# A change to a kernel

A Trainium2 kernel in Tile for eight cores. Each change is traced through the code before it is run; then its result is given, and at the end why.

## The inputs

From the reference program:

~~~python
D_MODEL = 1024
BATCH = 1
SEQ = 2048
DEPTH = 1
PLE_DIM = 256
D_MIX_SSD = D_MODEL
D_MIX_CONV = D_MODEL
D_MIX = D_MIX_SSD + D_MIX_CONV
SSD_HEAD_DIM = 64
SSD_HEADS = D_MIX_SSD // SSD_HEAD_DIM
SSD_GROUPS = 2
HEADS_PER_GROUP = SSD_HEADS // SSD_GROUPS
D_STATE = 64
SSD_CONV_W = 4
CHUNK = 128
SSD_CONV_DIM = D_MIX_SSD + 2 * SSD_GROUPS * D_STATE
SC_CONV_W = 3
IN_SPLITS = [SSD_CONV_DIM, SSD_HEADS, D_MIX_SSD, D_MIX_CONV, D_MIX_CONV, D_MIX_CONV, D_MIX_CONV]
IN_COLS = sum(IN_SPLITS)
EPS = 1e-6
kernel_name = "hybrid_ssd_shortconv_parallel_heads"
_drawn_inputs = setup_float32
def setup_float32(seed: int = 0) -> dict:
    key = jax.random.key(0)
    ks = jax.random.split(key, 16)
    f32 = jnp.float32
    x = jax.random.normal(ks[0], (BATCH, SEQ, D_MODEL), f32)
    p = jax.random.normal(ks[1], (DEPTH, BATCH, SEQ, PLE_DIM), f32)
    norm_pre = 1.0 + 0.05 * jax.random.normal(ks[2], (DEPTH, D_MODEL), f32)
    norm_post = 1.0 + 0.05 * jax.random.normal(ks[3], (DEPTH, D_MODEL), f32)
    w_in = jax.random.normal(ks[4], (DEPTH, D_MODEL, IN_COLS), f32) * D_MODEL ** -0.5
    ssd_conv_w = jax.random.normal(ks[5], (DEPTH, SSD_CONV_W, SSD_CONV_DIM), f32) * SSD_CONV_W ** -0.5
    ssd_conv_b = 0.02 * jax.random.normal(ks[6], (DEPTH, SSD_CONV_DIM), f32)
    dt0 = jnp.exp(jax.random.uniform(ks[7], (DEPTH, SSD_HEADS), f32,
                                     math.log(1e-3), math.log(1e-1)))
    dt_bias = dt0 + jnp.log(-jnp.expm1(-dt0))
    a_log = jnp.log(jax.random.uniform(ks[8], (DEPTH, SSD_HEADS), f32, 1.0, 16.0))
    d_skip = 1.0 + 0.05 * jax.random.normal(ks[9], (DEPTH, SSD_HEADS), f32)
    ssd_norm = 1.0 + 0.05 * jax.random.normal(ks[10], (DEPTH, D_MIX_SSD), f32)
    sc_conv_w = jax.random.normal(ks[11], (DEPTH, SC_CONV_W, D_MIX_CONV), f32) * SC_CONV_W ** -0.5
    w_out = jax.random.normal(ks[12], (DEPTH, D_MIX, D_MODEL), f32) * D_MIX ** -0.5
    w_ple_gate = jax.random.normal(ks[13], (DEPTH, D_MODEL, D_MODEL), f32) * D_MODEL ** -0.5
    w_ple_proj = jax.random.normal(ks[14], (DEPTH, PLE_DIM, D_MODEL), f32) * (0.5 * PLE_DIM ** -0.5)
    return {"x": x, "p": p, "norm_pre": norm_pre, "norm_post": norm_post, "w_in": w_in,
            "ssd_conv_w": ssd_conv_w, "ssd_conv_b": ssd_conv_b, "dt_bias": dt_bias,
            "a_log": a_log, "d_skip": d_skip, "ssd_norm": ssd_norm, "sc_conv_w": sc_conv_w,
            "w_out": w_out, "w_ple_gate": w_ple_gate, "w_ple_proj": w_ple_proj}
def setup_float32(seed=0):
    import zlib
    import numpy as np
    out = dict(_drawn_inputs(seed))
    spreads = {}
    factors = {'ssd_conv_b': 3.442}
    for name, (base, spread) in spreads.items():
        noise = np.random.default_rng([zlib.crc32(name.encode()), seed]).standard_normal(out[name].shape)
        drawn = base * np.exp(spread * noise) if base else spread * noise
        out[name] = __import__('jax').numpy.asarray(drawn.astype(out[name].dtype))
    for name, factor in factors.items():
        out[name] = (out[name] * factor).astype(out[name].dtype)
    return out
def setup_inputs():
    return {k: jnp.asarray(v).astype(jnp.bfloat16) for k, v in setup_float32(0).items()}
~~~

## The kernel

This version passes the check below.

~~~python
import numpy as np
import concourse.bass as bass
import concourse.tile as tile
from concourse import mybir
from concourse.libnrt import PhysicalAddress, get_fabric, logical_to_physical_core_id
_CORES = 8
BF = mybir.dt.bfloat16
F32 = mybir.dt.float32
ACTF = mybir.ActivationFunctionType
ALU = mybir.AluOpType
L = 256
HALO = 4
LX = L + HALO
D = 1024
KT = D // 128
EPS = 1e-6
C_XS, C_B, C_C, C_DT, C_Z, C_H, C_SB, C_SC, C_ZS = 0, 1024, 1152, 1280, 1296, 2320, 3344, 4368, 5392
def input_shard_spec():
    eight = ("core_a", "core_b", "hbm")
    return {"p": (None, None, eight, None)}
def kernel(tc: tile.TileContext, ins: dict, outs: list) -> None:
    nc = tc.nc
    V, A, G, PE, SP = nc.vector, nc.scalar, nc.gpsimd, nc.tensor, nc.sync
    groups = [list(range(_CORES))]
    out = outs[0]
    x_in = ins["x"][0]
    p_in = ins["p"][0, 0]
    w_in = ins["w_in"][0].rearrange("(k p) c -> p k c", p=128)
    w_out = ins["w_out"][0].rearrange("(k p) c -> p k c", p=128)
    w_gate = ins["w_ple_gate"][0].rearrange("(k p) c -> p k c", p=128)
    w_proj = ins["w_ple_proj"][0].rearrange("(k p) c -> p k c", p=128)
    sel = np.zeros((48, 16, 128), np.float32)
    sel2 = np.zeros((48, 8, 128), np.float32)
    for h in range(16):
        for base in (0, 32):
            sel[base + h, h, :] = 1.0
            sel2[base + h, h % 8, 64 * (h // 8):64 * (h // 8) + 64] = 1.0
    import ml_dtypes
    bf = ml_dtypes.bfloat16
    sel_d = nc.inline_tensor(np.concatenate([sel.reshape(48, -1), sel2.reshape(48, -1)], 1).astype(bf), name="selc")
    tri = (np.arange(128)[None, :] >= np.arange(128)[:, None]).astype(np.float32)
    cb_np = np.concatenate([tri, np.eye(128, dtype=np.float32), np.full((128, 128), 1.0 / 512, np.float32)], 1)
    cbf_d = nc.inline_tensor(cb_np.astype(bf), name="cbfc")
    pid_sp = nc.sync.partition_id()
    pid_v = nc.vector.partition_id()
    from contextlib import ExitStack
    with ExitStack() as es:
        pool = es.enter_context(tc.sbuf_pool(name="main", bufs=1))
        wpool = es.enter_context(tc.sbuf_pool(name="wst", bufs=8))
        work = es.enter_context(tc.sbuf_pool(name="work", bufs=3))
        pj = es.enter_context(tc.psum_pool(name="pj", bufs=4))
        tp = es.enter_context(tc.psum_pool(name="tp", bufs=2))
        sp = es.enter_context(tc.psum_pool(name="sp", bufs=2))
        ET = mybir.EngineType
        es.enter_context(tc.manual_schedule(engines={ET.PE, ET.Activation, ET.DVE}))
        xt = pool.tile([128, 2, D], BF, name="xt")
        xh = pool.tile([HALO, D], BF, name="xh")
        for c in range(2):
            SP.dma_start(out=xt[:, c, :], in_=x_in[bass.ds(pid_sp * L + c * 128, 128), :])
        SP.dma_start(out=xh[:], in_=x_in[bass.ds((pid_sp * L + (2048 - HALO)) % 2048, HALO), :])
        cbf = pool.tile([128, 384], BF, name="cbf")
        A.dma_start(out=cbf[:], in_=cbf_d[:, :])
        triu, identb, ones512 = cbf[:, 0:128], cbf[:, 128:256], cbf[:, 256:384]
        rowv = lambda name: ins[name][0].rearrange("(t p) -> t p", p=128)
        kv = lambda name: ins[name][0].rearrange("k (t p) -> (k t) p", p=128)
        pn = pool.tile([8, 128], BF, name="pn")
        A.dma_start(out=pn[:], in_=rowv("norm_pre"))
        hb = pool.tile([16, 2], BF, name="hb")
        A.dma_start(out=hb[:, 0:1], in_=ins["dt_bias"][0].rearrange("(h o) -> h o", o=1))
        A.dma_start(out=hb[:, 1:2], in_=ins["a_log"][0].rearrange("(h o) -> h o", o=1))
        praw = pool.tile([50, 128], BF, name="praw")
        A.dma_start(out=praw[0:40, :], in_=kv("ssd_conv_w"))
        A.dma_start(out=praw[40:50, :], in_=rowv("ssd_conv_b"))
        selt = pool.tile([48, 24, 128], BF, name="selt")
        A.dma_start(out=selt[:], in_=sel_d[:, :].rearrange("k (h m) -> k h m", m=128))
        praw2 = pool.tile([40, 128], BF, name="praw2")
        dsk = pool.tile([40, 2], BF, name="dsk")
        G.dma_start(out=praw2[0:8, :], in_=rowv("ssd_norm"))
        G.dma_start(out=praw2[8:32, :], in_=kv("sc_conv_w"))
        G.dma_start(out=dsk[32:40, :], in_=ins["d_skip"][0].rearrange("(t q) -> t q", q=2))
        pt = pool.tile([128, 2, 256], BF, name="pt")
        npost = pool.tile([128, D], BF, name="npost")
        G.dma_start(out=pt[:], in_=p_in.rearrange("(c p) d -> p c d", p=128))
        G.dma_start(out=npost[:], in_=ins["norm_post"][0].partition_broadcast(128))
        def wload(c0, n, name):
            t = wpool.tile([128, KT, 512], BF, name=name, tag="w")
            SP.dma_start(out=t[:, :, 0:n], in_=w_in[:, :, c0:c0 + n])
            return t
        def wload4(src, i, name):
            t = wpool.tile([128, 4, D], BF, name=name, tag="w")
            SP.dma_start(out=t[:], in_=src[:, 4 * i:4 * i + 4, :])
            return t
        wB = wload(C_B, 272, "wB")
        wxs, wz = [None, None], [None, None]
        for i in range(2):
            wxs[i] = wload(C_XS + 512 * i, 512, "wxs")
            wz[i] = wload(C_Z + 512 * i, 512, "wz")
        wh, wc, wb, wzs = ([None, None] for _ in range(4))
        def sc_loads(i):
            wh[i] = wload(C_H + 512 * i, 512, "wh")
            wc[i] = wload(C_SC + 512 * i, 512, "wc")
            wb[i] = wload(C_SB + 512 * i, 512, "wb")
            wzs[i] = wload(C_ZS + 512 * i, 512, "wzs")
        sc_loads(0)
        warm = pool.tile([128, D], BF, name="warm", tag="xdd")
        nhalf = pool.tile([128, 1], F32, name="nhalf")
        hmask = pool.tile([HALO, 8], F32, name="hmask")
        onesf = pool.tile([16, 128], F32, name="onesf")
        epst = pool.tile([128, 1], F32, name="epst")
        identf = pool.tile([128, 128], F32, name="identf")
        TR = pool.tile([80, L], F32, name="TR")
        cs2 = pool.tile([48, L], BF, name="cs2")
        V.memset(warm[:], 0.0)
        G.memset(nhalf[:], -0.5)
        V.memset(hmask[:], 1.0)
        V.memset(hmask[:, 0:1], 0.0)
        V.memset(onesf[:], 1.0)
        V.memset(epst[:], EPS)
        V.memset(TR[:], 0.0)
        V.memset(cs2[:], 0.0)
        wps = pj.tile([128, 512], F32, name="warm_ps", tag="pj")
        for i in range(14):
            PE.matmul(out=wps[:], lhsT=warm[:, 0:128], rhs=warm[:, 0:512], start=True, stop=True)
        par0 = pool.tile([128, 8], F32, name="par0")
        npre_b = par0[:]
        pp_ps = sp.tile([128, 8], BF, name="pp_ps", tag="sp")
        PE.transpose(out=pp_ps[:], in_=pn[:], identity=identb[0:8, 0:8])
        hbf = pool.tile([16, 4], F32, name="hbf")
        V.tensor_copy(out=hbf[:, 0:2], in_=hb[:])
        A.activation(out=hbf[:, 2:3], in_=hbf[:, 1:2], func=ACTF.Exp)
        xnT = pool.tile([128, KT, LX], BF, name="xnT")
        zs = pool.tile([128, 8, L], BF, name="zs")
        st = pool.tile([128, 16], F32, name="st")
        xn = pool.tile([128, 2, D], BF, name="xn", tag="xn")
        xhn = xh
        def rstd_of(dst, src, n):
            V.tensor_scalar(out=dst, in0=src, scalar1=1.0 / n, scalar2=EPS, op0=ALU.mult, op1=ALU.add)
            G.tensor_tensor(out=dst, in0=dst, in1=nhalf[0:dst.shape[0], :], op=ALU.pow)
        A.activation(out=xn[:, 0, :], in_=xt[:, 0, :], func=ACTF.Square, accum_out=st[:, 0:1])
        V.scalar_tensor_tensor(out=xn[:, 1, :], in0=xt[:, 1, :], scalar=1.0, in1=xt[:, 1, :], op0=ALU.mult, op1=ALU.mult, accum_out=st[:, 1:2])
        rstd_of(st[:, 3:4], st[:, 0:1], D)
        V.tensor_copy(out=par0[:], in_=pp_ps[:])
        rstd_of(st[:, 4:5], st[:, 1:2], D)
        A.activation(out=zs[0:HALO, 0:4, :].rearrange("p a b -> p (a b)"), in_=xh[:], func=ACTF.Square, accum_out=st[0:HALO, 2:3])
        tps = []
        for c in range(2):
            V.tensor_scalar(out=xn[:, c, :], in0=xt[:, c, :], scalar1=st[:, 3 + c:4 + c], scalar2=None, op0=ALU.mult)
            pr = []
            for h, pl in enumerate((tp, sp)):
                ps = pl.tile([128, 4, 128], BF, name="xT_ps", tag="tp" if h == 0 else "sp")
                for k in range(4):
                    PE.transpose(out=ps[:, k, :], in_=xn[:, c, (4 * h + k) * 128:(4 * h + k + 1) * 128], identity=identb)
                pr.append(ps)
            tps.append(pr)
        rstd_of(st[0:HALO, 5:6], st[0:HALO, 2:3], D)
        V.tensor_copy(out=identf[:], in_=identb)
        for c in range(2):
            o = HALO + c * 128
            V.tensor_tensor(out=xnT[:, 0:4, o:o + 128], in0=tps[c][0][:],
                            in1=npre_b[:, 0:4].unsqueeze(2).to_broadcast([128, 4, 128]), op=ALU.mult)
            for k in range(4, KT):
                A.activation(out=xnT[:, k, o:o + 128], in_=tps[c][1][:, k - 4, :], func=ACTF.Copy, scale=npre_b[:, k:k + 1])
        V.tensor_scalar(out=xhn[:], in0=xh[:], scalar1=st[0:HALO, 5:6], scalar2=hmask[0:HALO, bass.ds(pid_v, 1)], op0=ALU.mult, op1=ALU.mult)
        def proj(w, co, m, halo=True, name="pj"):
            ps = pj.tile([128, 512], F32, name=name, tag="pj")
            n0 = 0 if halo else HALO
            for k in range(KT):
                PE.matmul(out=ps[0:m, n0:LX], lhsT=w[:, k, co:co + m], rhs=xnT[:, k, n0:LX], start=(k == 0), stop=(k == KT - 1))
            return ps
        dtp = proj(wB, 256, 16, halo=False, name="dt_ps")
        psh = sp.tile([128, KT, HALO], BF, name="xh_ps", tag="sp")
        for k in range(KT):
            PE.transpose(out=psh[:, k, :], in_=xhn[:, k * 128:(k + 1) * 128], identity=identb[0:HALO, 0:HALO])
        V.tensor_tensor(out=xnT[:, :, 0:HALO], in0=psh[:], in1=npre_b.unsqueeze(2).to_broadcast([128, KT, HALO]), op=ALU.mult)
        par = pool.tile([128, 90], F32, name="par")
        pp2 = sp.tile([128, 50], BF, name="pp2", tag="sp")
        PE.transpose(out=pp2[:], in_=praw[:], identity=identb[0:50, 0:50])
        V.tensor_copy(out=par[:, 0:50], in_=pp2[:])
        cw = lambda k, t: par[:, k * 10 + t:k * 10 + t + 1]
        cbias = lambda t: par[:, 40 + t:41 + t]
        ssn = lambda t: par[:, 50 + t:51 + t]
        scw = lambda k, t: par[:, 58 + k * 8 + t:59 + k * 8 + t]
        dskp = lambda t: par[:, 82 + t:83 + t]
        xsT = pool.tile([128, 8, L], BF, name="xsT")
        BT = pool.tile([128, L], BF, name="BT")
        CT = pool.tile([128, L], BF, name="CT")
        def conv_copy(ps, t):
            acc = work.tile([128, L], F32, name="cacc", tag="cacc", bufs=3)
            A.activation(out=acc[:], in_=ps[:, HALO:LX], func=ACTF.Copy, scale=cw(3, t))
            return acc
        def conv_taps(ps, acc, t):
            for k in (2, 1, 0):
                sh = 3 - k
                V.scalar_tensor_tensor(out=acc[:], in0=ps[:, HALO - sh:LX - sh], scalar=cw(k, t), in1=acc[:], op0=ALU.mult, op1=ALU.add)
        def conv_silu(acc, t, dst):
            A.activation(out=dst, in_=acc[:], func=ACTF.Silu, bias=cbias(t))
        psB = proj(wB, 0, 128)
        A.activation(out=TR[0:16, :], in_=dtp[0:16, HALO:LX], func=ACTF.Softplus, bias=hbf[:, 0:1])
        A.preload_act_table_set("natural_log_exp_and_others")
        adt = pool.tile([16, L], F32, name="adt")
        V.tensor_scalar(out=adt[:], in0=TR[0:16, :], scalar1=hbf[:, 2:3], scalar2=-1.0, op0=ALU.mult, op1=ALU.mult)
        cs = pool.tile([16, L], F32, name="cs")
        ds = pool.tile([16, L], F32, name="ds")
        accB = conv_copy(psB, 8)
        for c in range(2):
            sl = slice(c * 128, (c + 1) * 128)
            V.tensor_tensor_scan(out=cs[:, sl], data0=onesf[:], data1=adt[:, sl], initial=0.0, op0=ALU.mult, op1=ALU.add)
            A.activation(out=ds[:, sl], in_=cs[:, sl], func=ACTF.Exp, scale=-1.0, bias=cs[:, c * 128 + 127:c * 128 + 128])
        V.tensor_copy(out=cs2[0:16, :], in_=cs[:])
        V.tensor_tensor(out=cs2[32:48, :], in0=cs[:], in1=cs2[0:16, :], op=ALU.subtract)
        V.tensor_copy(out=TR[64:80, :], in_=cs[:])
        psC = proj(wB, 128, 128)
        accC = conv_copy(psC, 9)
        conv_taps(psB, accB, 8)
        V.tensor_tensor(out=TR[32:48, :], in0=ds[:], in1=TR[0:16, :], op=ALU.mult)
        conv_taps(psC, accC, 9)
        px = [None] * 8
        acx = [None] * 8
        projx = lambda t: proj(wxs[t // 4], (t % 4) * 128, 128)
        px[0] = projx(0)
        ecs = pool.tile([128, 8, L], BF, name="ecs")
        Dt = pool.tile([128, 2, 8], F32, name="Dt")
        for jp in range(4):
            ps = sp.tile([128, 2, L], F32, name="ecs_ps", tag="sp")
            for q in range(2):
                PE.matmul(out=ps[:, q, :], lhsT=selt[:, 16 + 2 * jp + q, :], rhs=cs2[:], start=True, stop=True)
            A.activation(out=ecs[:, 2 * jp:2 * jp + 2, :], in_=ps[:], func=ACTF.Exp)
            A.activation(out=Dt[:, :, 2 * jp:2 * jp + 2], in_=ps[:].rearrange("p q (c l) -> p c q l", c=2)[:, :, :, 127], func=ACTF.Exp)
            if jp == 1:
                px[1] = projx(1)
        acx[0] = conv_copy(px[0], 0)
        TS = pool.tile([128, 2, 80], F32, name="TS")
        tsp = tp.tile([128, 2, 80], F32, name="tsp", tag="tp")
        for c in range(2):
            PE.transpose(out=tsp[:, c, :], in_=TR[:, c * 128:(c + 1) * 128], identity=identf[0:80, 0:80])
        V.tensor_copy(out=TS[:], in_=tsp[:])
        conv_silu(accB, 8, BT[:])
        conv_silu(accC, 9, CT[:])
        conv_taps(px[0], acx[0], 0)
        snd = pool.tile([128, 528], BF, name="snd")
        V.tensor_tensor(out=snd[:, 512:528].bitcast(F32), in0=Dt[:, 0], in1=Dt[:, 1], op=ALU.mult)
        diff = pool.tile([128, 2, 16, 128], F32, name="diff", tag="d16")
        E = pool.tile([128, 2, 16, 128], BF, name="E")
        cbm = pool.tile([128, 2, 2, 128], BF, name="cbm")
        Bs = pool.tile([128, 2, 128], BF, name="Bs")
        dps = [None] * 8
        def dmm(hp):
            dps[hp] = sp.tile([128, 2, L], F32, name="cs_ps", tag="sp")
            for q in range(2):
                PE.matmul(out=dps[hp][:, q, :], lhsT=selt[:, 2 * hp + q, :], rhs=cs2[:], start=True, stop=True)
        def diff_v(h):
            for c in range(2):
                V.tensor_scalar(out=diff[:, c, h, :], in0=dps[h // 2][:, h % 2, c * 128:(c + 1) * 128],
                                scalar1=TS[:, c, 64 + h:65 + h], scalar2=0.0, op0=ALU.subtract, op1=ALU.min)
        def diff_a(h):
            for c in range(2):
                A.activation(out=diff[:, c, h, :], in_=dps[h // 2][:, h % 2, c * 128:(c + 1) * 128],
                             func=ACTF.Relu, scale=-1.0, bias=TS[:, c, 64 + h:65 + h])
        def zt(t):
            ps = proj(wz[t // 4], (t % 4) * 128, 128, halo=False)
            A.activation(out=zs[:, t, :], in_=ps[:, HALO:LX], func=ACTF.Silu)
        def cbt():
            for g in range(2):
                ps = tp.tile([128, 2, 128], F32, name="cb_ps", tag="tp")
                for c in range(2):
                    sl = slice(c * 128, (c + 1) * 128)
                    PE.matmul(out=ps[:, c, :], lhsT=BT[64 * g:64 * g + 64, sl], rhs=CT[64 * g:64 * g + 64, sl], start=True, stop=True)
                V.tensor_tensor(out=cbm[:, g], in0=ps[:], in1=triu.unsqueeze(1).to_broadcast([128, 2, 128]), op=ALU.mult)
            bps = tp.tile([128, 2, 128], BF, name="b_ps", tag="tp")
            for c in range(2):
                PE.transpose(out=bps[:, c, :], in_=BT[:, c * 128:(c + 1) * 128], identity=identb)
            V.tensor_copy(out=Bs[:], in_=bps[:])
        def diff_pair(hp):
            for h in (2 * hp, 2 * hp + 1):
                if hp % 2 == 0:
                    diff_v(h)
                else:
                    diff_a(h)
        for t in range(1, 8):
            if t > 1:
                px[t] = projx(t)
            acx[t] = conv_copy(px[t], t)
            conv_silu(acx[t - 1], t - 1, xsT[:, t - 1, :])
            conv_taps(px[t], acx[t], t)
            dmm(t - 1)
            zt(t - 1)
            diff_pair(t - 1)
            if t == 2:
                cbt()
        conv_silu(acx[7], 7, xsT[:, 7, :])
        dmm(7)
        zt(7)
        diff_pair(7)
        V.tensor_copy(out=praw2[32:40, :].rearrange("t (q j) -> t q j", q=2),
                      in_=dsk[32:40, :].unsqueeze(2).to_broadcast([8, 2, 64]))
        pp3 = sp.tile([128, 40], BF, name="pp3", tag="sp")
        PE.transpose(out=pp3[:], in_=praw2[:], identity=identb[0:40, 0:40])
        V.tensor_copy(out=par[:, 50:90], in_=pp3[:])
        xd = pool.tile([128, 2, 16, 64], BF, name="xd", tag="xd")
        xdd = pool.tile([128, 2, 16, 64], BF, name="xdd", tag="xdd")
        xps = []
        def xst(c):
            ps = tp.tile([128, 16, 64], BF, name="xs_ps", tag="tp")
            for t in range(8):
                PE.transpose(out=ps[:, 2 * t:2 * t + 2, :].rearrange("p q j -> p (q j)"), in_=xsT[:, t, c * 128:(c + 1) * 128], identity=identb)
            V.tensor_tensor(out=xdd[:, c], in0=ps[:], in1=TS[:, c, 32:48].unsqueeze(2).to_broadcast([128, 16, 64]), op=ALU.mult)
            xps.append(ps)
        ymix = pool.tile([128, 16, L], BF, name="ymix")
        def sc_h(t):
            i, q = t // 4, t % 4
            hps = proj(wh[i], q * 128, 128)
            hs = work.tile([128, LX], BF, name="hs", tag="hs")
            A.activation(out=hs[:], in_=hps[:, 0:LX], func=ACTF.Copy)
            return hs
        def sc_c(t, hs):
            i, q = t // 4, t % 4
            cps = proj(wc[i], q * 128, 128)
            u = work.tile([128, LX], BF, name="u", tag="u")
            V.tensor_tensor(out=u[:], in0=cps[:, 0:LX], in1=hs[:], op=ALU.mult)
            va = work.tile([128, L], F32, name="va", tag="f1")
            A.activation(out=va[:], in_=u[:, HALO:LX], func=ACTF.Copy, scale=scw(2, t))
            for k in (1, 0):
                sh = 2 - k
                V.scalar_tensor_tensor(out=va[:], in0=u[:, HALO - sh:LX - sh], scalar=scw(k, t), in1=va[:], op0=ALU.mult, op1=ALU.add)
            return va
        def sc_b(t, va):
            i, q = t // 4, t % 4
            bps_ = proj(wb[i], q * 128, 128, halo=False)
            vb = work.tile([128, L], BF, name="vb", tag="vb")
            V.tensor_tensor(out=vb[:], in0=bps_[:, HALO:LX], in1=va[:], op=ALU.mult)
            return vb
        def sc_z(t, vb):
            i, q = t // 4, t % 4
            zps = proj(wzs[i], q * 128, 128, halo=False)
            zz = work.tile([128, L], BF, name="zz", tag="zz")
            A.activation(out=zz[:], in_=zps[:, HALO:LX], func=ACTF.Silu)
            V.tensor_tensor(out=ymix[:, 8 + t, :], in0=vb[:], in1=zz[:], op=ALU.mult)
        def sc(t):
            sc_z(t, sc_b(t, sc_c(t, sc_h(t))))
        hs0 = sc_h(0)
        xst(0)
        va0 = sc_c(0, hs0)
        xst(1)
        vb0 = sc_b(0, va0)
        S = []
        for c in range(2):
            sps = sp.tile([128, 8, 64], F32, name="st_ps", tag="sp")
            for g in range(2):
                PE.matmul(out=sps[64 * g:64 * g + 64], lhsT=Bs[:, c, 64 * g:64 * g + 64], rhs=xdd[:, c, 8 * g:8 * g + 8, :], start=True, stop=True)
            S.append(sps)
        S0 = pool.tile([128, 8, 64], F32, name="S0")
        A.activation(out=S0[:], in_=S[0][:], func=ACTF.Copy)
        s1 = pool.tile([128, 8, 64], F32, name="s1")
        V.tensor_tensor(out=s1[:], in0=S0[:], in1=Dt[:, 1].unsqueeze(2).to_broadcast([128, 8, 64]), op=ALU.mult)
        V.tensor_tensor(out=snd[:, 0:512].rearrange("p (j q) -> p j q", j=8), in0=s1[:], in1=S[1][:], op=ALU.add)
        R = pool.tile([128, _CORES, 528], BF, name="R")
        with tc.collective(replica_groups=groups, shared_outs=[R[:]], sems=1) as cc:
            (recv,) = cc.sems
            inc = cc.remote_dma_broadcast_einops(R[:], snd[:], remote_sem=recv, repeat="R p f -> S p R f")
            cc.wait_inc(recv, inc, acquire=[R[:]])
        sc_z(0, vb0)
        for c in range(2):
            V.tensor_tensor(out=xd[:, c], in0=xps[c][:], in1=TS[:, c, 0:16].unsqueeze(2).to_broadcast([128, 16, 64]), op=ALU.mult)
        dv = diff[:].rearrange("p c (h o q) l -> p c h o (q l)", o=2, q=2)
        Ev = E[:].rearrange("p c (h o q) l -> p c h o (q l)", o=2, q=2)
        hs1 = sc_h(1)
        A.preload_act_table_set("natural_log_exp_and_others")
        for o in range(2):
            for c in range(2):
                A.activation(out=Ev[:, c, :, o, :], in_=dv[:, c, :, o, :], func=ACTF.Exp, scale=1.0 - 2.0 * o)
        va1 = sc_c(1, hs1)
        vb1 = sc_b(1, va1)
        sc_z(1, vb1)
        sc_loads(1)
        def mm_(c, g):
            V.tensor_tensor(out=E[:, c, 8 * g:8 * g + 8, :], in0=E[:, c, 8 * g:8 * g + 8, :],
                            in1=cbm[:, g, c, :].unsqueeze(1).to_broadcast([128, 8, 128]), op=ALU.mult)
        mm_(0, 0)
        mm_(0, 1)
        sc(2)
        mm_(1, 0)
        mm_(1, 1)
        sc(3)
        V.tensor_tensor(out=ecs[:], in0=ecs[:], in1=CT[:].unsqueeze(1).to_broadcast([128, 8, L]), op=ALU.mult)
        wp = pool.tile([128, 2, D], BF, name="wp")
        SP.dma_start(out=wp[:], in_=w_proj)
        wo = [None] * 4
        for i in (2, 3, 0, 1):
            wo[i] = wload4(w_out, i, "wo")
        wg = [wload4(w_gate, i, "wg") for i in range(2)]
        Pall = pool.tile([128, _CORES, 8, 64], F32, name="Pall", tag="d16")
        G.memset(Pall[:, 0], 0.0)
        Rs = lambda r: R[:, r, 0:512].rearrange("p (j q) -> p j q", j=8)
        G.tensor_copy(out=Pall[:, 1], in_=Rs(0))
        for r in range(1, 7):
            G.tensor_tensor(out=Pall[:, r + 1], in0=Pall[:, r], in1=R[:, r, 512:528].bitcast(F32).unsqueeze(2).to_broadcast([128, 8, 64]), op=ALU.mult)
            G.tensor_tensor(out=Pall[:, r + 1], in0=Pall[:, r + 1], in1=Rs(r), op=ALU.add)
        sc(4)
        sc(5)
        prev = pool.tile([128, 2, 8, 64], BF, name="prev")
        pf = pool.tile([128, 8, 64], F32, name="pf")
        V.tensor_copy(out=pf[:], in_=Pall[:, bass.ds(pid_v, 1)].rearrange("p o j q -> p (o j) q"))
        V.tensor_copy(out=prev[:, 0], in_=pf[:])
        V.tensor_tensor(out=pf[:], in0=pf[:], in1=Dt[:, 0].unsqueeze(2).to_broadcast([128, 8, 64]), op=ALU.mult)
        V.tensor_tensor(out=prev[:, 1], in0=pf[:], in1=S0[:], op=ALU.add)
        yz = pool.tile([128, 8, L], BF, name="yz", tag="xdd")
        sq = pool.tile([128, 8, L], BF, name="sq", tag="xn")
        def ybank(b):
            ps = sp.tile([128, 2, L], F32, name="y_ps", tag="sp")
            for tt in range(2):
                for q in range(2):
                    h = 2 * (2 * b + tt) + q
                    for c in range(2):
                        PE.matmul(out=ps[64 * q:64 * q + 64, tt, c * 128:(c + 1) * 128], lhsT=xd[:, c, h, :], rhs=E[:, c, h, :],
                                  start=(tt == 0 and c == 0), stop=False, skip_group_check=True)
            for tt in range(2):
                for q in range(2):
                    h = 2 * (2 * b + tt) + q
                    g, j = h // 8, h % 8
                    for c in range(2):
                        PE.matmul(out=ps[64 * q:64 * q + 64, tt, c * 128:(c + 1) * 128], lhsT=prev[64 * g:64 * g + 64, c, j, :],
                                  rhs=ecs[64 * g:64 * g + 64, j, c * 128:(c + 1) * 128], start=False, stop=True, skip_group_check=True)
            for tt in range(2):
                t = 2 * b + tt
                yt = work.tile([128, L], F32, name="yt", tag="f1")
                V.scalar_tensor_tensor(out=yt[:], in0=xsT[:, t, :], scalar=dskp(t), in1=ps[:, tt, :], op0=ALU.mult, op1=ALU.add)
                V.tensor_tensor(out=yz[:, t, :], in0=yt[:], in1=zs[:, t, :], op=ALU.mult)
                A.activation(out=sq[:, t, :], in_=yz[:, t, :], func=ACTF.Square)
        hs6 = sc_h(6)
        ybank(0)
        va6 = sc_c(6, hs6)
        vb6 = sc_b(6, va6)
        ybank(1)
        sc_z(6, vb6)
        hs7 = sc_h(7)
        ybank(2)
        va7 = sc_c(7, hs7)
        vb7 = sc_b(7, va7)
        ybank(3)
        sc_z(7, vb7)
        pT = pool.tile([128, 2, L], BF, name="pT")
        pps = tp.tile([128, 2, L], BF, name="pT_ps", tag="tp")
        for c in range(2):
            for k in range(2):
                PE.transpose(out=pps[:, k, c * 128:(c + 1) * 128], in_=pt[:, c, k * 128:(k + 1) * 128], identity=identb)
        V.tensor_copy(out=pT[:], in_=pps[:])
        rs = pool.tile([128, 2, L], F32, name="rs")
        ssp = sp.tile([128, 2, L], F32, name="ss_ps", tag="sp")
        A.preload_act_table_set("natural_log_exp_and_others")
        mix = [[None, None], [None, None]]
        def mixk(c, n, ks):
            if mix[c][n] is None:
                mix[c][n] = pj.tile([128, 512], F32, name="mix_ps", tag="pj")
            for k in ks:
                PE.matmul(out=mix[c][n][:], lhsT=ymix[:, k, c * 128:(c + 1) * 128], rhs=wo[k // 4][:, k % 4, n * 512:(n + 1) * 512], start=(k == 8), stop=(k == 7))
        SCK, SSK = range(8, 16), range(0, 8)
        ple = pool.tile([128, 2, D], BF, name="ple")
        def plet(c, n):
            ps = tp.tile([128, 512], F32, name="ple_ps", tag="tp")
            for k in range(2):
                PE.matmul(out=ps[:], lhsT=pT[:, k, c * 128:(c + 1) * 128], rhs=wp[:, k, n * 512:(n + 1) * 512], start=(k == 0), stop=(k == 1))
            A.activation(out=ple[:, c, n * 512:(n + 1) * 512], in_=ps[:], func=ACTF.Copy, scale=0.5)
        mixk(0, 0, range(8, 15))
        for g in range(2):
            for i in range(4):
                PE.matmul(out=ssp[:, g, :], lhsT=ones512, rhs=sq[:, 4 * g + i, :], start=(i == 0), stop=(i == 3))
        A.activation(out=rs[:], in_=ssp[:], func=ACTF.Ln, bias=epst[:])
        A.activation(out=rs[:], in_=rs[:], func=ACTF.Exp, scale=-0.5)
        for g in range(2):
            for i in range(4):
                t = 4 * g + i
                V.scalar_tensor_tensor(out=ymix[:, t, :], in0=yz[:, t, :], scalar=ssn(t), in1=rs[:, g, :], op0=ALU.mult, op1=ALU.mult)
        mixk(0, 0, [15])
        mixk(0, 1, SCK)
        plet(0, 0)
        plet(0, 1)
        mixk(1, 0, SCK)
        plet(1, 0)
        plet(1, 1)
        mixk(1, 1, SCK)
        x2 = pool.tile([128, 2, D], BF, name="x2", tag="xd")
        x2T = pool.tile([128, 2, KT, 128], BF, name="x2T")
        st2 = pool.tile([128, 2, 4], F32, name="st2")
        junk = pool.tile([128, D], BF, name="junk", tag="xdd")
        every = [[wpool.tile([128, _CORES - 1, 512], BF, name=f"ev{c}{n}", tag="w") for n in range(2)] for c in range(2)]
        ov = out[0].rearrange("(r c p) d -> c p r d", c=2, p=128)
        def post(c):
            V.tensor_tensor(out=st2[:, c, 2:3], in0=st2[:, c, 0:1], in1=st2[:, c, 1:2], op=ALU.add)
            rstd_of(st2[:, c, 3:4], st2[:, c, 2:3], D)
            for n in range(2):
                ps = tp.tile([128, 4, 128], BF, name="x2T_ps", tag="tp")
                sl = slice(n * 512, (n + 1) * 512)
                t1 = work.tile([128, 512], F32, name="t1", tag="t1", bufs=2)
                V.scalar_tensor_tensor(out=t1[:], in0=mix[c][n][:], scalar=st2[:, c, 3:4], in1=npost[:, sl], op0=ALU.mult, op1=ALU.mult)
                V.tensor_tensor(out=x2[:, c, sl], in0=t1[:], in1=xt[:, c, sl], op=ALU.add)
                for k in range(4 * n, 4 * n + 4):
                    PE.transpose(out=ps[:, k - 4 * n, :], in_=x2[:, c, k * 128:(k + 1) * 128], identity=identb)
                A.activation(out=x2T[:, c, 4 * n:4 * n + 4, :], in_=ps[:], func=ACTF.Copy)
        def gate(c, n, cc):
            sl = slice(n * 512, (n + 1) * 512)
            ps = pj.tile([128, 512], F32, name="g_ps", tag="pj")
            for k in range(KT):
                PE.matmul(out=ps[:], lhsT=x2T[:, c, k, :], rhs=wg[k // 4][:, k % 4, sl], start=(k == 0), stop=(k == KT - 1))
            th = work.tile([128, 512], BF, name="th", tag="th", bufs=2)
            A.activation(out=th[:], in_=ps[:], func=ACTF.Tanh, scale=0.5)
            return th
        def emit(c, n, th, cc):
            sl = slice(n * 512, (n + 1) * 512)
            o1 = work.tile([128, 512], BF, name="o1", tag="o1", bufs=2)
            V.scalar_tensor_tensor(out=o1[:], in0=th[:], scalar=1.0, in1=ple[:, c, sl], op0=ALU.add, op1=ALU.mult)
            ot = work.tile([128, 512], BF, name="ot", tag="ot", bufs=4)
            V.tensor_tensor(out=ot[:], in0=o1[:], in1=x2[:, c, sl], op=ALU.add)
            SP.dma_start(out=ov[c, :, 0, sl], in_=ot[:])
            ev, sem = every[c][n], cc.sems[2 * c + n]
            for arm in tc.SwitchCoreId(engines=[mybir.EngineType.Pool, mybir.EngineType.SP], n=128):
                r = arm.logical % _CORES
                at = [PhysicalAddress.from_phys(logical_to_physical_core_id(arm.logical - r + q)) for q in range(_CORES)]
                root = at[0]
                mask = lambda q: get_fabric().get_dma_mask(at[q].rid, int(at[q].se_id), root.rid, int(root.se_id))
                if r == 0:
                    cc.wait_entry_barrier(synchronizes=[ev[:]])
                    cc.wait_inc(sem, sum(mask(q).bit_count() for q in range(1, _CORES)), acquire=[ev[:]])
                    SP.dma_start(out=ov[c, :, 1:, sl], in_=ev[:])
                else:
                    cc.remote_dma(ev[:, r - 1, :], ot[:], remote_sem=sem, pid=root.pnc, routing_id=root.rid, dma_engine_mask=mask(r))
        with tc.collective(replica_groups=groups, shared_outs=[every[c][n][:] for c in range(2) for n in range(2)], sems=4) as cc:
            for n in range(2):
                mixk(0, n, SSK)
                A.activation(out=junk[:, n * 512:(n + 1) * 512], in_=mix[0][n][:], func=ACTF.Square, accum_out=st2[:, 0, n:n + 1])
            for n in range(2):
                mixk(1, n, SSK)
            post(0)
            for n in range(2):
                A.activation(out=junk[:, n * 512:(n + 1) * 512], in_=mix[1][n][:], func=ACTF.Square, accum_out=st2[:, 1, n:n + 1])
            th0 = gate(0, 0, cc)
            th1 = gate(0, 1, cc)
            post(1)
            emit(0, 0, th0, cc)
            emit(0, 1, th1, cc)
            th0 = gate(1, 0, cc)
            emit(1, 0, th0, cc)
            th1 = gate(1, 1, cc)
            emit(1, 1, th1, cc)
~~~

## The check

Each version is built for the chip and then run in the instruction-level simulator with its race detector on. The run must end, and the outputs must be finite and agree with the reference within bounds. A version can fail by a data race, a semaphore race, a deadlock, NaN or inf, wrong values, a read of memory that it has not written, or a refusal by the build. The simulator fills memory that was never written with NaN and refuses most reads of bytes that still belong to an earlier tile. Tile gives a tile its slot at its first write; tiles of one tag take their slots in the order in which the code first writes them, while other ready work may be reordered; a deadlock over slots is found when the kernel is built. The race detector takes semaphore waits and drains, with what follows from them, as order. Queue order serves between TensorE's matmuls and transposes, except in the row-tile case below; on another engine it does not order a compute instruction's write after an earlier compute instruction's read, whatever the distance. It also counts as data races, when nothing orders them, two engines on one PSUM bank and 32-partition quadrant, reads included; two matmuls from different row tiles of one tiling mode into one bank and quadrant; and two Pool instructions in which different Q7 cores both read or both write the same 16 partitions, the cores being counted from each operand's start partition. A wait on an engine's compute instruction covers its earlier compute instructions. Most reads of SBUF or PSUM bytes last written under another tensor's name are refused, padding included.

## Change 1, to the kernel above

~~~diff
--- before.py
+++ after.py
@@ -260,16 +260,17 @@
             ps = proj(wz[t // 4], (t % 4) * 128, 128, halo=False)
             A.activation(out=zs[:, t, :], in_=ps[:, HALO:LX], func=ACTF.Silu)
         def cbt():
-            for g in range(2):
-                ps = tp.tile([128, 2, 128], F32, name="cb_ps", tag="tp")
-                for c in range(2):
-                    sl = slice(c * 128, (c + 1) * 128)
-                    PE.matmul(out=ps[:, c, :], lhsT=BT[64 * g:64 * g + 64, sl], rhs=CT[64 * g:64 * g + 64, sl], start=True, stop=True)
-                V.tensor_tensor(out=cbm[:, g], in0=ps[:], in1=triu.unsqueeze(1).to_broadcast([128, 2, 128]), op=ALU.mult)
+            ps = tp.tile([128, 2, 2, 128], F32, name="cb_ps", tag="tp")
             bps = tp.tile([128, 2, 128], BF, name="b_ps", tag="tp")
             for c in range(2):
                 PE.transpose(out=bps[:, c, :], in_=BT[:, c * 128:(c + 1) * 128], identity=identb)
+            for g in range(2):
+                for c in range(2):
+                    sl = slice(c * 128, (c + 1) * 128)
+                    PE.matmul(out=ps[:, g, c, :], lhsT=BT[64 * g:64 * g + 64, sl], rhs=CT[64 * g:64 * g + 64, sl], start=True, stop=True)
             V.tensor_copy(out=Bs[:], in_=bps[:])
+            V.tensor_tensor(out=cbm[:].rearrange("p g c l -> p (g c) l"), in0=ps[:].rearrange("p g c l -> p (g c) l"),
+                            in1=triu.unsqueeze(1).to_broadcast([128, 4, 128]), op=ALU.mult)
         def diff_pair(hp):
             for h in (2 * hp, 2 * hp + 1):
                 if hp % 2 == 0:
@@ -365,19 +366,25 @@
         Ev = E[:].rearrange("p c (h o q) l -> p c h o (q l)", o=2, q=2)
         hs1 = sc_h(1)
         A.preload_act_table_set("natural_log_exp_and_others")
-        for o in range(2):
-            for c in range(2):
-                A.activation(out=Ev[:, c, :, o, :], in_=dv[:, c, :, o, :], func=ACTF.Exp, scale=1.0 - 2.0 * o)
+        def e_exp(o, c):
+            A.activation(out=Ev[:, c, :, o, :], in_=dv[:, c, :, o, :], func=ACTF.Exp, scale=1.0 - 2.0 * o)
+        e_exp(0, 0)
         va1 = sc_c(1, hs1)
+        e_exp(1, 0)
         vb1 = sc_b(1, va1)
+        hs2 = sc_h(2)
+        e_exp(0, 1)
+        va2 = sc_c(2, hs2)
+        e_exp(1, 1)
         sc_z(1, vb1)
+        vb2 = sc_b(2, va2)
         sc_loads(1)
         def mm_(c, g):
             V.tensor_tensor(out=E[:, c, 8 * g:8 * g + 8, :], in0=E[:, c, 8 * g:8 * g + 8, :],
                             in1=cbm[:, g, c, :].unsqueeze(1).to_broadcast([128, 8, 128]), op=ALU.mult)
         mm_(0, 0)
         mm_(0, 1)
-        sc(2)
+        sc_z(2, vb2)
         mm_(1, 0)
         mm_(1, 1)
         sc(3)
@@ -482,7 +489,9 @@
         x2T = pool.tile([128, 2, KT, 128], BF, name="x2T")
         st2 = pool.tile([128, 2, 4], F32, name="st2")
         junk = pool.tile([128, D], BF, name="junk", tag="xdd")
-        every = [[wpool.tile([128, _CORES - 1, 512], BF, name=f"ev{c}{n}", tag="w") for n in range(2)] for c in range(2)]
+        evt = [wpool.tile([128, _CORES - 1, 512], BF, name=f"ev{i}", tag="w") for i in range(4)]
+        ev3 = evt[3][:].rearrange("p r (h d) -> p h r d", h=2)
+        every = [evt[0][:], evt[1][:], evt[2][:], ev3[:, 0], ev3[:, 1]]
         ov = out[0].rearrange("(r c p) d -> c p r d", c=2, p=128)
         def post(c):
             V.tensor_tensor(out=st2[:, c, 2:3], in0=st2[:, c, 0:1], in1=st2[:, c, 1:2], op=ALU.add)
@@ -490,54 +499,56 @@
             for n in range(2):
                 ps = tp.tile([128, 4, 128], BF, name="x2T_ps", tag="tp")
                 sl = slice(n * 512, (n + 1) * 512)
-                t1 = work.tile([128, 512], F32, name="t1", tag="t1", bufs=2)
+                t1 = work.tile([128, 512], BF, name="t1", tag="t1", bufs=2)
                 V.scalar_tensor_tensor(out=t1[:], in0=mix[c][n][:], scalar=st2[:, c, 3:4], in1=npost[:, sl], op0=ALU.mult, op1=ALU.mult)
                 V.tensor_tensor(out=x2[:, c, sl], in0=t1[:], in1=xt[:, c, sl], op=ALU.add)
                 for k in range(4 * n, 4 * n + 4):
                     PE.transpose(out=ps[:, k - 4 * n, :], in_=x2[:, c, k * 128:(k + 1) * 128], identity=identb)
                 A.activation(out=x2T[:, c, 4 * n:4 * n + 4, :], in_=ps[:], func=ACTF.Copy)
-        def gate(c, n, cc):
-            sl = slice(n * 512, (n + 1) * 512)
+        PIECES = [(0, 0, 512), (0, 512, 512), (1, 0, 512), (1, 512, 256), (1, 768, 256)]
+        def gate(i):
+            c, lo, n = PIECES[i]
             ps = pj.tile([128, 512], F32, name="g_ps", tag="pj")
             for k in range(KT):
-                PE.matmul(out=ps[:], lhsT=x2T[:, c, k, :], rhs=wg[k // 4][:, k % 4, sl], start=(k == 0), stop=(k == KT - 1))
+                PE.matmul(out=ps[:, 0:n], lhsT=x2T[:, c, k, :], rhs=wg[k // 4][:, k % 4, lo:lo + n], start=(k == 0), stop=(k == KT - 1))
             th = work.tile([128, 512], BF, name="th", tag="th", bufs=2)
-            A.activation(out=th[:], in_=ps[:], func=ACTF.Tanh, scale=0.5)
+            A.activation(out=th[:, 0:n], in_=ps[:, 0:n], func=ACTF.Tanh, scale=0.5)
             return th
-        def emit(c, n, th, cc):
-            sl = slice(n * 512, (n + 1) * 512)
+        def emit(i, th, cc):
+            c, lo, n = PIECES[i]
+            sl = slice(lo, lo + n)
             o1 = work.tile([128, 512], BF, name="o1", tag="o1", bufs=2)
-            V.scalar_tensor_tensor(out=o1[:], in0=th[:], scalar=1.0, in1=ple[:, c, sl], op0=ALU.add, op1=ALU.mult)
+            V.scalar_tensor_tensor(out=o1[:, 0:n], in0=th[:, 0:n], scalar=1.0, in1=ple[:, c, sl], op0=ALU.add, op1=ALU.mult)
             ot = work.tile([128, 512], BF, name="ot", tag="ot", bufs=4)
-            V.tensor_tensor(out=ot[:], in0=o1[:], in1=x2[:, c, sl], op=ALU.add)
-            SP.dma_start(out=ov[c, :, 0, sl], in_=ot[:])
-            ev, sem = every[c][n], cc.sems[2 * c + n]
+            V.tensor_tensor(out=ot[:, 0:n], in0=o1[:, 0:n], in1=x2[:, c, sl], op=ALU.add)
+            A.dma_start(out=ov[c, :, 0, sl], in_=ot[:, 0:n])
+            ev, sem = every[i], cc.sems[i]
             for arm in tc.SwitchCoreId(engines=[mybir.EngineType.Pool, mybir.EngineType.SP], n=128):
                 r = arm.logical % _CORES
                 at = [PhysicalAddress.from_phys(logical_to_physical_core_id(arm.logical - r + q)) for q in range(_CORES)]
                 root = at[0]
                 mask = lambda q: get_fabric().get_dma_mask(at[q].rid, int(at[q].se_id), root.rid, int(root.se_id))
                 if r == 0:
-                    cc.wait_entry_barrier(synchronizes=[ev[:]])
-                    cc.wait_inc(sem, sum(mask(q).bit_count() for q in range(1, _CORES)), acquire=[ev[:]])
-                    SP.dma_start(out=ov[c, :, 1:, sl], in_=ev[:])
+                    cc.wait_entry_barrier(synchronizes=[ev])
+                    cc.wait_inc(sem, sum(mask(q).bit_count() for q in range(1, _CORES)), acquire=[ev])
+                    SP.dma_start(out=ov[c, :, 1:, sl], in_=ev)
                 else:
-                    cc.remote_dma(ev[:, r - 1, :], ot[:], remote_sem=sem, pid=root.pnc, routing_id=root.rid, dma_engine_mask=mask(r))
-        with tc.collective(replica_groups=groups, shared_outs=[every[c][n][:] for c in range(2) for n in range(2)], sems=4) as cc:
+                    cc.remote_dma(ev[:, r - 1, :], ot[:, 0:n], remote_sem=sem, pid=root.pnc, routing_id=root.rid, dma_engine_mask=mask(r))
+        def sqsum(c, n):
+            A.activation(out=junk[:, n * 512:(n + 1) * 512], in_=mix[c][n][:], func=ACTF.Square, accum_out=st2[:, c, n:n + 1])
+        with tc.collective(replica_groups=groups, shared_outs=every, sems=len(PIECES)) as cc:
             for n in range(2):
                 mixk(0, n, SSK)
-                A.activation(out=junk[:, n * 512:(n + 1) * 512], in_=mix[0][n][:], func=ACTF.Square, accum_out=st2[:, 0, n:n + 1])
+                sqsum(0, n)
             for n in range(2):
                 mixk(1, n, SSK)
+            sqsum(1, 0)
             post(0)
-            for n in range(2):
-                A.activation(out=junk[:, n * 512:(n + 1) * 512], in_=mix[1][n][:], func=ACTF.Square, accum_out=st2[:, 1, n:n + 1])
-            th0 = gate(0, 0, cc)
-            th1 = gate(0, 1, cc)
+            sqsum(1, 1)
+            th0 = gate(0)
+            th1 = gate(1)
+            emit(0, th0, cc)
             post(1)
-            emit(0, 0, th0, cc)
-            emit(0, 1, th1, cc)
-            th0 = gate(1, 0, cc)
-            emit(1, 0, th0, cc)
-            th1 = gate(1, 1, cc)
-            emit(1, 1, th1, cc)
+            emit(1, th1, cc)
+            for i in range(2, 5):
+                emit(i, gate(i), cc)
~~~

### Trace

1. The hunks in order:
- `cbt`: two `cb_ps` tiles `[128, 2, 128]` F32 (tag `tp`) become one `[128, 2, 2, 128]` F32 tile. The transposes of `BT` into `b_ps` come first, and one vector multiply writes all of `cbm`.
- E stage: the four Exp activations are spread between `sc_c(1)`, `sc_b(1)`, `sc_h(2)` and `sc_c(2)`. `sc(2)` is split, with tags `pj`, `hs`, `u`, `f1`, `vb`, `zz`.
- `every`: four tiles of tag `w` become `evt`; `evt[3]` is split into two half-width views.
- `post`: `t1` goes from F32 to BF.
- `gate`/`emit`: indexed by `PIECES`, five pieces. The own-rows store moves from SP to the ACT queue.
- Collective: `sems` goes from 4 to 5; `sqsum`, `post`, `gate` and `emit` are reordered.

2. `cbt`, size and slots. The new `ps` holds 2·2·128·4 = 2048 bytes per partition, exactly one bank. Before the call, tag `tp` has `tsp`, which is free after `V.tensor_copy(out=TS[:], in_=tsp[:])`. First writes now run `b_ps` then `cb_ps`, which need two slots, and `bufs=2`. Neither write needs the other tile to be released, so no slot cycle arises here.

3. `cbt`, vector operands. `ps` viewed as `p (g c) l` is `[128, 4, 128]`. `cbm` is contiguous, so its view is also `[128, 4, 128]`, in the same g, c order that `cbm[:, g, c, :]` reads in `mm_`. `triu` broadcasts over 4. There is one PSUM input and one SBUF input, and the output is in SBUF. The values match the old form.

4. `cbt`, the matmuls. The order is (g,c) = (0,0), (0,1), (1,0), (1,1). Each is `lhsT=BT[64 * g:64 * g + 64, sl], rhs=CT[64 * g:64 * g + 64, sl]`, so K = 64 and M = 128.
- For g = 0 the operands start at partition 0, giving row tile 0.
- For g = 1 they start at partition 64, giving row tile 64.
- Both use the same tiling mode, 64 rows by 128 columns.
- Outputs: (0,0) writes bytes 0–511 of the bank, (0,1) 512–1023, (1,0) 1024–1535, (1,1) 1536–2047, each on all 128 partitions and so in all four quadrants.

5. Question: does anything order (0,1) against (1,0)? They are adjacent on TensorE. The transposes stand before all four. `V.tensor_copy(out=Bs[:], in_=bps[:])` and the vector multiply follow all four. No wait lies between g = 0 and g = 1. The data dependencies of both are `BT` and `CT`, written long before by the ACT Silu, so they give no edge between the pair.

The Trainium skill's PSUM page says that different row tiles may not access the same bank at the same time, that the ISA does not restrict this, and that software must synchronise them. It reports a collision error at four or more fp32 columns, and these have 128. Disjoint columns do not help, because the rule is per bank and quadrant. Tile gives two TensorE instructions queue order only, which does not serve across row tiles. Before the change each g had its own tile, hence its own bank. Finding: a race between row tiles 0 and 64 in one bank, on every schedule.

6. Is this shape already present elsewhere in a passing form? In `ybank(b)` the `prev[64 * g:64 * g + 64, ...]` matmuls have `g = h // 8` with h = 4b..4b+3, so one tile sees only g = 0 (b = 0, 1) or only g = 1 (b = 2, 3). The `xd` matmuls there have K = 128, which is another mode. The `st_ps` matmuls have K = 128 and differ by column. So no other PSUM tile mixes row tiles of one mode, and the passing code is no counterexample.

7. Could `has_written` spoil values there as well? `start=True` on (1,0) clears bits, not data, and nothing accumulates, so the g = 0 sums would stay. No further fault.

8. E stage. `e_exp` covers (0,0), (1,0), (0,1), (1,1): the same four halves, all before `mm_(0, 0)`. Tag `hs` has 3 buffers and holds hs1 and hs2; `f1` holds va1 and va2; `vb` holds vb1 and vb2. The `pj` tiles come in the order h1, c1, b1, h2, c2, z1, b2, z2 over four slots, each with a reader issued before the fourth later tile. `sc_h(2)` uses `wh[0]`, which is loaded already. `sc_loads(1)` takes the slots of `wxs` and `wz`, whose last reads lie earlier. It closes.

9. `every`. `ev3` is `[128, 2, 7, 256]`, so `ev3[:, 0]` and `ev3[:, 1]` are disjoint halves of one 512-wide row. Tag `w` still takes four tiles. For piece 3, `ov[c, :, 1:, 512:768]` is `[128, 7, 256]`, as is `ev`; piece 4 takes 768:1024. Semaphores are `cc.sems[0..4]`, one per piece, each met by its own seven senders' `mask(q)` counts. No shared count is left.

10. Tail order. `post(0)` needs `st2[:, 0, 0:2]`, written by `sqsum(0, n)`. `post(1)` follows both `sqsum(1, 0)` and `sqsum(1, 1)`. `gate(0)` and `gate(1)` take the `pj` slots of `mix[0][0]` and `mix[0][1]`, last read in `post(0)`; `gate(2)` follows `post(1)`. `th` has two buffers: 0 and 1 are live together, and `emit(0)` and `emit(1)` precede `gate(2)`. The `ot` slots number four for five pieces; the fifth waits on the reads of the first, with no return edge. The BF `t1` adds one rounding to a bf16 residual sum, which is small.

11. Weighing: the tail, semaphores and slots close. The merged `cb_ps` bank is the one fault, present on every schedule and met early, before the exchange. The version is expected to fail as a data race in PSUM between the g = 0 and g = 1 matmuls of `cbt`.

Verdict before the run: it fails with a data race (chance of passing: 4 in 100).

### Result

The version failed with a data race.

~~~text
concourse.bass_interp.WorkerRaceCondition: Worker process crashed during simulation: 1 (exit code 1), 2 (exit code 1), 3 (exit code 1), 4 (exit code 1), 5 (exit code 1), 6 (exit code 1), 7 (exit code 1), 8 (exit code 1)
Worker 1 raised bass_rust.PsumBankConflict: PSUM bank conflict (core 0): PE WRITE(cb_ps_428) and the earlier PE WRITE(cb_ps_428) both use PSUM bank 4, partitions 0-31, and nothing orders them: the earlier instruction is PE instruction #242 and engine PE is only synchronized with PE instructions through #178. PSUM collision: two Tensor Engine matmuls from different row tiles (stationary operands at SBUF partitions 0 and 64, tiling mode 64x128) write the same PSUM bank quadrant (partitions 0-127 and 0-127) without ordering. The PE array runs different row tiles of one tiling mode concurrently; o [cut]
Prior Instruction I-433 :  PE Matmult out=[dt.float32@cb_ps_428_set+128:[[512, 128], [1, 128]]] in=[dt.bfloat16@CT_272_set+128:[[256, 64], [1, 128]], dt.bfloat16@BT_271_set+128:[[256, 64], [1, 128]]] start_tensor_calc=True stop_tensor_calc=True tile_size=(64, 128) tile_position=(0, 0) ldweights=False  layer=timed_kernel
Current Instruction I-434 :  PE Matmult out=[dt.float32@cb_ps_428_set+256:[[512, 128], [1, 128]]] in=[dt.bfloat16@CT_272_set+16384:[[256, 64], [1, 128]], dt.bfloat16@BT_271_set+16384:[[256, 64], [1, 128]]] start_tensor_calc=True stop_tensor_calc=True tile_size=(64, 128) tile_position=(64, 0) ldweights=False  layer=timed_kernel
Prior Instruction Traceback:
File "kernel.py", line 290, in kernel
cbt()
File "kernel.py", line 270, in cbt
PE.matmul(out=ps[:, g, c, :], lhsT=BT[64 * g:64 * g + 64, sl], rhs=CT[64 * g:64 * g + 64, sl], start=True, stop=True)
~~~

## Trying a fix

Steps 4 and 5 found this. I-433 is (g,c) = (0,1), `cb_ps_428` offset +128, row tile 0; I-434 is (1,0), offset +256, row tile 64. Both use bank 4; PE is synchronized only through #178, short of #242. Each g needs its own bank.

~~~diff
--- before.py
+++ after.py
@@ -261,15 +261,14 @@
             A.activation(out=zs[:, t, :], in_=ps[:, HALO:LX], func=ACTF.Silu)
         def cbt():
-            ps = tp.tile([128, 2, 2, 128], F32, name="cb_ps", tag="tp")
             bps = tp.tile([128, 2, 128], BF, name="b_ps", tag="tp")
             for c in range(2):
                 PE.transpose(out=bps[:, c, :], in_=BT[:, c * 128:(c + 1) * 128], identity=identb)
+            V.tensor_copy(out=Bs[:], in_=bps[:])
             for g in range(2):
+                ps = tp.tile([128, 2, 128], F32, name="cb_ps", tag="tp")
                 for c in range(2):
                     sl = slice(c * 128, (c + 1) * 128)
-                    PE.matmul(out=ps[:, g, c, :], lhsT=BT[64 * g:64 * g + 64, sl], rhs=CT[64 * g:64 * g + 64, sl], start=True, stop=True)
-            V.tensor_copy(out=Bs[:], in_=bps[:])
-            V.tensor_tensor(out=cbm[:].rearrange("p g c l -> p (g c) l"), in0=ps[:].rearrange("p g c l -> p (g c) l"),
-                            in1=triu.unsqueeze(1).to_broadcast([128, 4, 128]), op=ALU.mult)
+                    PE.matmul(out=ps[:, c, :], lhsT=BT[64 * g:64 * g + 64, sl], rhs=CT[64 * g:64 * g + 64, sl], start=True, stop=True)
+                V.tensor_tensor(out=cbm[:, g], in0=ps[:], in1=triu.unsqueeze(1).to_broadcast([128, 2, 128]), op=ALU.mult)
         def diff_pair(hp):
             for h in (2 * hp, 2 * hp + 1):
~~~

Each g now writes its own `cb_ps` tile, so row tiles 0 and 64 never share a live bank. Three tiles pass through two `tp` slots; the second `cb_ps` waits for `b_ps`, whose copy now stands before it, so no slot cycle arises. The transposes stay first; only the joint multiply is lost. The main remaining risk is a fault the race hid in the tail: the two views of `evt[3]`, the fifth semaphore, or the BF `t1`. Chance of passing: 85 in 100.

The patched version passed the check.

The run confirms that a tile per g cures the race; the patched version was not run on a chip. "Each g needs its own bank" is too strong: an order between the two row tiles would also do. The patch gives up the joint multiply and makes the second `cb_ps` wait for the copy out of `b_ps`. The E-stage and tail hunks passed only together, so none is proven alone.

## Why change 1 failed

The deciding rule is on the Trainium skill's PSUM page: matmuls from different row tiles of one tiling mode must not write one bank and quadrant unordered, and disjoint columns do not help. Before the change, a separate `cb_ps` tile for each g put the two row tiles in different banks while both tiles were live.

A chip would be harmed: the page reports error 1004 at four or more fp32 columns, and these matmuls have 128.

The trace in hindsight. Steps 4 and 5 decided it: they named the shared bank, both row tiles and the very pair that the message prints.

Step 7 holds for what it asks: clearing `has_written` bits leaves the g = 0 data in place, and nothing accumulates. It does not cover the collision itself, for which the skill page gives error 1004 or wrong sums.

The patched version keeps the E-stage and tail hunks unchanged, so its pass bears out the slots of steps 8 and 10 and the semaphores of step 9. It rewrites `cbt`, so step 2 rests on the failing version instead: that one was built, where a deadlock over slots would have been found, and reached the simulator. Step 6's claim about `ybank` likewise stands in the patched version.

To carry over. When PSUM tiles are merged into one bank, check the start partitions of the matmul operands with K below 128: writers from different row tiles of one tiling mode that share a 32-partition quadrant need separate banks or an order between them, even when their columns are disjoint.
